# A change to a kernel

A Trainium2 kernel in Tile. Each change is traced through the code before it is run; then its result is given, and at the end why.

## The inputs

From the reference program:

~~~python
D_MODEL = 1024
BATCH = 1
SEQ = 1024
DEPTH = 1
GRID_W = 64
HEAD_DIM = 64
N_HEADS_DIL = 8
N_HEADS_NA = 8
WIDTH_DIL = N_HEADS_DIL * HEAD_DIM
WIDTH_NA = N_HEADS_NA * HEAD_DIM
DIL_PATTERNS = ((128, 1), (512, 4), (2048, 16))
QUERY_BLOCK = 64
NA_ROWS_MAX = 8
NA_COLS = 16
T5_BUCKETS = 32
T5_MAX_DISTANCE = 1024
D_FF = 2816
CONV_WIDTH = 3
RMS_EPS = 1e-6
IN_SPLITS = (WIDTH_DIL, WIDTH_DIL, WIDTH_DIL, WIDTH_NA, WIDTH_NA, WIDTH_NA, D_MODEL, D_MODEL)
IN_COLS = sum(IN_SPLITS)
kernel_name = "hybrid_dilated_neighbourhood_gated_encoder"
_drawn_inputs = setup_inputs
def setup_inputs(seed: int = 0) -> dict:
    key = jax.random.key(seed)
    ks = jax.random.split(key, 20)
    f32 = jnp.float32
    nrm = lambda k, shape, s: (jax.random.normal(k, shape, f32) * s)
    return {
        "x": nrm(ks[0], (BATCH, SEQ, D_MODEL), 1.0),
        "c": nrm(ks[1], (BATCH, D_MODEL), 1.0),
        "w_ada": nrm(ks[2], (DEPTH, D_MODEL, 6 * D_MODEL), D_MODEL ** -0.5),
        "b_ada": nrm(ks[3], (DEPTH, 6 * D_MODEL), 0.02),
        "g_mix": 1.0 + nrm(ks[4], (DEPTH, D_MODEL), 0.02),
        "w_in": nrm(ks[5], (DEPTH, D_MODEL, IN_COLS), D_MODEL ** -0.5),
        "rel_bias": nrm(ks[6], (T5_BUCKETS, N_HEADS_DIL), 0.5),
        "na_rpb": nrm(ks[7], (DEPTH, N_HEADS_NA, 2 * NA_ROWS_MAX - 1, 2 * NA_COLS - 1), 0.5),
        "w_branch_dil": nrm(ks[8], (DEPTH, WIDTH_DIL, D_MODEL), WIDTH_DIL ** -0.5),
        "w_branch_na": nrm(ks[9], (DEPTH, WIDTH_NA, D_MODEL), WIDTH_NA ** -0.5),
        "w_out": nrm(ks[10], (DEPTH, D_MODEL, D_MODEL), D_MODEL ** -0.5),
        "g_ffn": 1.0 + nrm(ks[11], (DEPTH, D_MODEL), 0.02),
        "w_up": nrm(ks[12], (DEPTH, D_MODEL, 2 * D_FF), D_MODEL ** -0.5),
        "conv_w": nrm(ks[13], (DEPTH, CONV_WIDTH, 2 * D_FF), CONV_WIDTH ** -0.5),
        "conv_b": nrm(ks[14], (DEPTH, 2 * D_FF), 0.01),
        "w_down": nrm(ks[15], (DEPTH, D_FF, D_MODEL), D_FF ** -0.5),
        "g_final": 1.0 + nrm(ks[16], (D_MODEL,), 0.02),
    }
def setup_inputs(seed=0):
    import zlib
    import numpy as np
    out = dict(_drawn_inputs(seed))
    spreads = {}
    factors = {'g_mix': 8.0, 'g_ffn': 4.053, 'conv_b': 21.502, 'g_final': 8.289}
    for name, (base, spread) in spreads.items():
        noise = np.random.default_rng([zlib.crc32(name.encode()), seed]).standard_normal(out[name].shape)
        drawn = base * np.exp(spread * noise) if base else spread * noise
        out[name] = __import__('jax').numpy.asarray(drawn.astype(out[name].dtype))
    for name, factor in factors.items():
        out[name] = (out[name] * factor).astype(out[name].dtype)
    return out
~~~

## The kernel

This version passes the check below. Parts that the changes do not touch are left out, as marked.

~~~python
import contextlib
import math
import numpy as np
import concourse.bass as bass
from concourse import mybir
FT = mybir.dt.float32
FR = mybir.dt.float32r
AF = mybir.ActivationFunctionType
OP = mybir.AluOpType
PSUM = bass.MemoryType.PSUM
DRAM = bass.MemoryType.DRAM
S = 1024
D = 1024
KT = 8
FF = 22
EPS = 1e-6
NEG = -1e30
BIG = 3.0e38
G = 3
NA_T0 = (0, 2, 6, 10)
NA_NC = (6, 8, 8, 6)
def hybrid_encoder(tc, xT, c, w_ada, small, w_in, p1_bias, p23_bias, na_bias, ln2_mult, ident, w_br, w_out,
                   w_up, w_down, out):
    nc = tc.nc
    act, dve, pool, pe, sp = nc.scalar, nc.vector, nc.gpsimd, nc.tensor, nc.sync
    const = tc.alloc_tile_pool(name="const", bufs=1)
    wpool = tc.alloc_tile_pool(name="w", bufs=2)
    dram = tc.alloc_tile_pool(name="scr", bufs=1, space=DRAM)
    def f(ap):
        return ap.bitcast(FT)
    idt = const.tile([128, 128], FT, name="idt")
    sp.dma_start(idt, ident)
    sm = const.tile([128, 248], FT, name="sm")
    cs = const.tile([128, KT], FT, name="cs")
    sp.dma_start(cs, c)
    ones = const.tile([128, 1], FT, name="ones")
    dve.memset(ones, 1.0)
    ada = const.tile([128, 48], FT, name="ada")
    am1 = const.tile([128, KT], FT, name="am1")
    am2 = const.tile([128, KT], FT, name="am2")
    b_ada, g_mix, g_ffn, g_fin = sm[:, 0:48], sm[:, 48:56], sm[:, 56:64], sm[:, 64:72]
    conv = sm[:, 72:248].rearrange("p (j m) -> p j m", j=4)
    def split(raw, hi, lo, lo_eng):
        act.activation(hi, raw, AF.Copy)
        lo_eng.tensor_tensor(lo, raw, f(hi), OP.subtract)
    def w_load(src):
        raw = wpool.tile([128, KT, 128], FT, name="wraw")
        sp.dma_start(raw, src)
        return raw
    def w_split(raw, lo_eng):
        hi = wpool.tile([128, KT, 128], FR, name="whi")
        lo = wpool.tile([128, KT, 128], FR, name="wlo")
        split(raw, hi, lo, lo_eng)
        return hi, lo
    def weights(src, lo_eng):
        return w_split(w_load(src), lo_eng)
    def product(psum, w, moving, k0=0, n=KT):
        whi, wlo = w
        for k in range(n):
            mhi, mlo = moving(k)
            pe.matmul(psum, whi[:, k0 + k], mhi, start=k == 0, stop=False)
            pe.matmul(psum, whi[:, k0 + k], mlo, start=False, stop=False)
            pe.matmul(psum, wlo[:, k0 + k], mhi, start=False, stop=k == n - 1)
    halves = [slice(0, 512), slice(512, 1024)]
    hpool = tc.alloc_tile_pool(name="h", bufs=1, side="right")
    h = {}
    ps_g = tc.alloc_tile_pool(name="psg", bufs=2, space=PSUM)
    qkpool = tc.alloc_tile_pool(name="qk", bufs=3)
    def add_sums(pcol, sq, first):
        for t in range(4):
            pe.matmul(pcol[:, t:t + 1], sq[:, t * 128:(t + 1) * 128], ones, start=first and t == 0, stop=not first and t == 3,
                      skip_group_check=True)
    def rstd_of(pcol, n):
        r = wpool.tile([128, KT], FT, name="rs", bufs=2)
        dve.tensor_scalar(r[:, :n], pcol[:, :n], 1.0 / D, EPS, OP.mult, OP.add)
        act.activation(r[:, :n], r[:, :n], AF.Sqrt)
        dve.reciprocal(r[:, :n], r[:, :n])
        return r
    def bcast(r, psum_pool, tag, n=4):
        pb = psum_pool.tile([128, 512], FT, name="pbc", tag=tag)
        for t in range(n):
            pe.transpose(pb[:, t * 128:(t + 1) * 128], r[:, t:t + 1].to_broadcast([128, 128]), idt)
        return pb
    def h_tile(dtype=FR):
        return hpool.tile([128, 512], dtype, name="h", bufs=32)
    def ada_load(j):
        wt = []
        for t in range(KT):
            wt.append(work.tile([128, 512], FT, name="wada", bufs=14))
            sp.dma_start(wt[t], w_ada[j][:, t])
        return wt
    def ada_sums(j, parts):
        pa = ps_s.tile([128, 4], FT, name="pada", bufs=1)
        for i, (w, col) in enumerate(parts):
            for m in range(4):
                pe.matmul(pa[:, m:m + 1], w[:, m * 128:(m + 1) * 128], col, start=i + m == 0,
                          stop=i == len(parts) - 1 and m == 3, skip_group_check=True)
        dve.tensor_tensor(ada[:, 4 * j:4 * j + 4], pa, b_ada[:, 4 * j:4 * j + 4], OP.add)
    def ada_rows(wt, ts, acc=None):
        for t in ts:
            if acc is None:
                acc = wt[t]
                dve.tensor_scalar(acc, acc, cs[:, t:t + 1], None, OP.mult)
            else:
                dve.scalar_tensor_tensor(acc, wt[t], cs[:, t:t + 1], acc, OP.mult, OP.add)
    def ada_rows_pool(wt):
        for t in range(3):
            act.activation(wt[t], wt[t], AF.Copy, scale=cs[:, t:t + 1])
            if t:
                pool.tensor_tensor(wt[0], wt[0], wt[t], OP.add)
    def ada_join(wt):
        dve.tensor_tensor(wt[3], wt[3], wt[0], OP.add)
    def ada_chunk(j, wt):
        ada_rows(wt, range(KT))
        ada_sums(j, [(wt[0], ones)])
    def x_load(hf):
        x = []
        for k in range(KT):
            x.append(work.tile([128, 512], FT, name="xl", bufs=1) if hf + k == KT else h_tile(FT))
            sp.dma_start(x[k], xT[k][:, halves[hf]])
        return x
    def squares(x, eng):
        accs = [work.tile([128, 512], FT, name="sq", bufs=2) for _ in range(2)]
        for k in range(KT):
            acc = accs[k // 4]
            sq = work.tile([128, 512], FT, name="mt", bufs=4) if k % 4 else acc
            act.activation(sq, x[k], AF.Square)
            if k % 4:
                eng[k // 4].tensor_tensor(acc, acc, sq, OP.add)
        pcol = ps_s.tile([128, KT], FT, name="pcol")
        add_sums(pcol, accs[0], True)
        add_sums(pcol, accs[1], False)
        return pcol
    def norm_bcast(pcol):
        pb = bcast(rstd_of(pcol, 4), ps_s, "pbc")
        bc = work.tile([128, 512], FT, name="mt", bufs=4)
        act.activation(bc, pb, AF.Copy)
        return pb, bc
    def scale_x(x, pb, bc, ks, e):
        for k in ks:
            e.tensor_tensor(x[k], x[k], pb if e is dve else bc, OP.mult)
    def modulate(x, hf, ks, lo_eng):
        for k in ks:
            a, b = am1[:, k:k + 1], ada[:, k:k + 1]
            hi, lo = h[hf, k] = h_tile(), h_tile()
            act.activation(hi, x[k], AF.Identity, bias=b, scale=a)
            t = work.tile([128, 512], FT, name="mt", bufs=4)
            dve.tensor_scalar(t, x[k], a, b, OP.mult, OP.add)
            lo_eng[k % 2].tensor_tensor(lo, t, f(hi), OP.subtract)
    def v_load(br, hv):
        return [w_load(w_in[(8, 20)[br] + 2 * hv + t]) for t in range(2)]
    def v_split(raws):
        hi = work.tile([128, KT, 256], FR, name="vwh")
        lo = work.tile([128, KT, 256], FR, name="vwl")
        for t in range(2):
            cc = slice(t * 128, t * 128 + 128)
            split(raws[t], hi[:, :, cc], lo[:, :, cc], pool)
        return hi, lo
    work = tc.alloc_tile_pool(name="start", bufs=2, reuse_waits="tile")
    ps_s = tc.alloc_tile_pool(name="psst", bufs=1, space=PSUM, reuse_waits="tile")
    sig = work.tile([128, KT], FT, name="sig", bufs=1)
    act.activation(sig, cs, AF.Sigmoid)
    dve.tensor_tensor(cs, cs, sig, OP.mult)
    def am1_part(j):
        ks = slice(4 * j, 4 * j + 4)
        dve.scalar_tensor_tensor(am1[:, ks], ada[:, 8 + 4 * j:12 + 4 * j], 1.0, g_mix[:, ks], OP.add, OP.mult)
    with tc.manual_schedule(engines={e.engine for e in (sp, act, dve, pool, pe)}):
        x = [x_load(0)]
        sp.dma_start(sm, small)
        ada_w = {j: ada_load(j) for j in (2, 0)}
        qk_raw = [w_load(w_in[0]), w_load(w_in[4])]
        ada_w.update({j: ada_load(j) for j in (3, 1)})
        pcol = squares(x[0], (dve, dve))
        ada_rows_pool(ada_w[2])
        ada_rows(ada_w[2], (3, 4))
        pb, bc = norm_bcast(pcol)
        ada_rows(ada_w[2], (5, 6), ada_w[2][3])
        ada_join(ada_w[2])
        ada_rows_pool(ada_w[0])
        scale_x(x[0], pb, bc, range(4), dve)
        scale_x(x[0], pb, bc, range(4, 8), pool)
        ada_sums(2, [(ada_w[2][3], ones), (ada_w[2][7], cs[:, 7:8])])
        am1_part(0)
        ada_rows(ada_w[0], range(3, 7))
        ada_join(ada_w[0])
        ada_rows(ada_w[0], (7,), ada_w[0][3])
        ada_sums(0, [(ada_w[0][3], ones)])
        qk_w = [w_split(r, e) for r, e in zip(qk_raw, (dve, pool))]
        modulate(x[0], 0, range(4), (dve, dve))
        for j in (3, 1):
            ada_rows_pool(ada_w[j])
            ada_rows(ada_w[j], range(3, 7))
            ada_join(ada_w[j])
            ada_sums(j, [(ada_w[j][3], ones), (ada_w[j][7], cs[:, 7:8])])
        am1_part(1)
        modulate(x[0], 0, range(4, 8), (dve, pool))
    with tc.manual_schedule(engines={sp.engine}):
        v_raw = v_load(0, 0)
        x.append(x_load(1))
        v_w = v_split(v_raw)
        pb, bc = norm_bcast(squares(x[1], (dve, pool)))
        scale_x(x[1], pb, bc, range(0, 8, 2), dve)
        scale_x(x[1], pb, bc, range(1, 8, 2), pool)
        modulate(x[1], 1, range(8), (dve, pool))
        ada_w = {j: ada_load(j) for j in (4, 5)}
    def qk_tiles(br, pr, ws=None):
        qt, kt = ((0, 4), (12, 16))[br]
        qs = [qkpool.tile([128, S], FR, name="qs") for _ in range(2)]
        ks = [qkpool.tile([128, S], FR, name="ks") for _ in range(2)]
        kl = qkpool.tile([128, S], FR, name="kl", bufs=2)
        w = ws[0] if ws else weights(w_in[qt + pr], pool)
        for hf, cols in enumerate(halves):
            p = ps_g.tile([128, 512], FT, name="pj")
            product(p, w, lambda k: h[hf, k])
            for i in range(2):
                a, b = slice(64 * i, 64 * i + 64), slice(64 - 64 * i, 128 - 64 * i)
                if br == 0:
                    parts = [(qs[i][:, cols], p)]
                else:
                    qv = qs[i].rearrange("p (c w r t) -> p r w c t", c=4, w=16, r=4)
                    pv = p.rearrange("p (r w c t) -> p r w c t", r=2, w=16, c=4)
                    parts = [(qv[:, cols.start // 256 + r], pv[:, r]) for r in range(2)]
                for d, pp in parts:
                    act.activation(d[a], pp[a], AF.Copy)
                    dve.tensor_tensor(d[b], pp[a], f(d[a]), OP.subtract)
        qb = []
        if br == 0:
            for i in range(2):
                q = qkpool.tile([128, S], FR, name="qb", bufs=2)
                for r in range(4):
                    pool.tensor_scalar(q.rearrange("p (b r j) -> p r b j", b=8, r=4)[:, r],
                                       f(qs[i][:, 256 * r:256 * r + 256]).rearrange("p (b j) -> p b j", b=8), 1.0, None,
                                       OP.mult)
                qb.append(q)
        w = ws[1] if ws else weights(w_in[kt + pr], pool)
        for hf, cols in enumerate(halves):
            p = ps_g.tile([128, 512], FT, name="pj")
            product(p, w, lambda k: h[hf, k])
            for i in range(2):
                a, b = slice(64 * i, 64 * i + 64), slice(64 - 64 * i, 128 - 64 * i)
                act.activation(ks[i][a, cols], p[a], AF.Copy, scale=0.125)
                act.activation(ks[i][b, cols], p[a], AF.Copy, scale=0.125)
                dve.scalar_tensor_tensor(kl[a, cols], p[a], 0.125, f(ks[i][a, cols]), OP.mult, OP.subtract)
        return qs, ks, kl, qb
    va_s = dram.tile([S, 512], FT, name="vas")
    va_b = dram.tile([9, 128, 512], FT, name="vab")
    vb_c = dram.tile([S, 512], FT, name="vbc")
    vb_s = [dram.tile([64 * n, 512], FT, name=f"vb{cb}") for cb, n in enumerate(NA_NC)]
    g_scr = dram.tile([16, 128, S], FT, name="gs")
    o_scr = [dram.tile([4, 128, S], FT, name=n) for n in ("oa", "ob")]
    def va_load(head, work):
        cc = slice(64 * head, 64 * head + 64)
        vr = work.tile([128, 17, 64], FT, name="vr", bufs=1)
        sp.dma_start(vr[:, 0:8], va_s.rearrange("(t p) n -> p t n", p=128)[:, :, cc])
        sp.dma_start(vr[:, 8:15], va_b[1:8].rearrange("j p n -> p j n")[:, :, cc])
        for x_, j in ((15, 0), (16, 8)):
            sp.dma_start(vr[0:64, x_], va_b[j, 0:64, cc])
        return vr
    def va_chunks(cc):
        v4 = va_s.rearrange("(r t) n -> r t n", r=4)[:, :, cc]
        for r in range(4):
            sp.dma_start(va_b[1:8, 32 * r:32 * r + 32, cc], v4[r, 16:240].rearrange("(j p) n -> j p n", p=32))
        for j, t0 in ((0, 0), (8, 240)):
            sp.dma_start(va_b[j, 0:64, cc].rearrange("(r p) n -> r p n", r=4), v4[:, t0:t0 + 16])
    def vb_load(head, work):
        cc = slice(64 * head, 64 * head + 64)
        vr = work.tile([128, 17, 64], FT, name="vr", bufs=1)
        for cb in range(4):
            n = NA_NC[cb]
            sp.dma_start(vr[:16 * n, 4 * cb:4 * cb + 4], vb_s[cb].rearrange("(g p) n -> p g n", g=4)[:, :, cc])
        return vr
    def vb_chunks(cc):
        for cb in range(4):
            t0, n = NA_T0[cb], NA_NC[cb]
            for r in range(4):
                sp.dma_start(vb_s[cb].rearrange("(w r t) n -> r w t n", r=4, t=n)[r, :, :, cc],
                             vb_c[256 * r:256 * r + 256, cc].rearrange("(w t) n -> w t n", t=16)[:, t0:t0 + n])
    qk = qk_tiles(0, 0, qk_w)
    for br in range(2):
        for hv in range(2):
            hi, lo = v_w if br + hv == 0 else v_split(v_load(br, hv))
            for st in range(8):
                p = ps_s.tile([128, 256], FT, name="pv", bufs=3)
                sc = slice(st % 4 * 128, st % 4 * 128 + 128)
                for k in range(KT):
                    hhi, hlo = (t[:, sc] for t in h[st // 4, k])
                    pe.matmul(p, hhi, hi[:, k], start=k == 0, stop=False)
                    pe.matmul(p, hhi, lo[:, k], start=False, stop=False)
                    pe.matmul(p, hlo, hi[:, k], start=False, stop=k == KT - 1)
                vs = work.tile([128, 256], FT, name="vs", bufs=3)
                act.activation(vs, p, AF.Copy)
                sp.dma_start((va_s, vb_c)[br][st * 128:st * 128 + 128, hv * 256:hv * 256 + 256], vs)
            (va_chunks, vb_chunks)[br](slice(hv * 256, hv * 256 + 256))
            for j in range(2):
                jj = 4 + 4 * br + 2 * hv + j
                ada_chunk(jj, ada_w[jj] if jj < 6 else ada_load(jj))
    dve.scalar_tensor_tensor(am2, ada[:, 32:40], 1.0, g_ffn, OP.add, OP.mult)
    work.release()
    ps_s.release()
    ps_a = tc.alloc_tile_pool(name="psa", bufs=2, space=PSUM, reuse_waits="tile")
    def finish_o(po, dst):
        act.activation(dst, po[64:128], AF.Copy)
        dve.tensor_tensor(dst, po[0:64], dst, OP.add)
    def block_chunks(b):
        lo, hi = 32 * b - 16, 32 * b + 16
        if b == 0:
            return ((16, 48), (0, 16)), 192, 192
        if b == 7:
            return ((240, 256), (208, 240)), 0, 192
        return ((lo, hi), (hi, hi + 32)), 64, 256
    def attend_dil(pr, qk, work):
        qs, ks, kl, qb = qk
        u = [work.tile([128, S], FT, name=n) for n in ("u1", "u23")]
        st = work.tile([128, 2, 4, 8], FT, name="st")
        for i in range(2):
            head = 2 * pr + i
            a = slice(64 * i, 64 * i + 64)
            k4 = ks[i].rearrange("p (r t) -> p r t", r=4)
            l4 = kl.rearrange("p (r t) -> p r t", r=4)
            bt = work.tile([128, 768], FT, name="bias", bufs=2)
            sp.dma_start(bt[:, 0:384], p1_bias[head])
            sp.dma_start(bt[:, 384:768], p23_bias[head])
            pool.tensor_tensor(bt[:, 384:768], bt[:, 384:768], lnm, OP.add)
            vr = va_load(head, work)
            vv = work.tile([128, 17, 128], FR, name="vv")
            for m, cs_ in ((128, slice(0, 15)), (64, slice(15, 17))):
                act.activation(vv[:m, cs_, 0:64], vr[:m, cs_], AF.Copy)
                pool.tensor_tensor(vv[:m, cs_, 64:128], vr[:m, cs_], f(vv[:m, cs_, 0:64]), OP.subtract)
            def softmax(d, bias, pp, mi, li):
                dve.tensor_tensor_reduce(pp, d, bias, -1.0, BIG, OP.add, OP.min, mi)
                act.activation(pp, pp, AF.Exp, bias=mi, scale=-1.0, accum_out=li)
            def split_t(pt, m=128, c0=0, c1=512, tt=None):
                th, tl = tt or (work.tile([128, 512], FR, name="th", bufs=3), work.tile([128, 512], FR, name="tl", bufs=3))
                act.activation(th[:m, c0:c1], pt[:m, c0:c1], AF.Copy)
                dve.tensor_tensor(tl[:m, c0:c1], pt[:m, c0:c1], f(th[:m, c0:c1]), OP.subtract)
                return th, tl
            for r in range(4):
                s = ps_a.tile([128, 512], FT, name="S")
                P = work.tile([128, 2, 256], FT, name="P", bufs=5)
                for g in range(2):
                    d = s[:, 256 * g:256 * g + 256]
                    qc = slice(256 * r + 128 * g, 256 * r + 128 * g + 128)
                    kc = slice(256 * r, 256 * r + 256)
                    pe.matmul(d, qs[i][:, qc], ks[i][:, kc], start=True, stop=False)
                    pe.matmul(d, qs[i][a, qc], kl[a, kc], start=False, stop=True)
                    e = 2 * r + g
                    softmax(d, bt[:, 512 - 128 * g:768 - 128 * g], P[:, g], st[:, i, 2, e:e + 1], st[:, i, 3, e:e + 1])
                pt = ps_a.tile([128, 512], FT, name="T")
                for kc in range(2):
                    for g in range(2):
                        pe.transpose(pt[:, 256 * kc + 128 * g:256 * kc + 128 * g + 128],
                                     P[:, g, 128 * kc:128 * kc + 128], idt)
                tt = split_t(pt)
                if r % 2 == 0:
                    po = ps_a.tile([128, 512], FT, name="O")
                for kc in range(2):
                    for x_, t in enumerate(tt):
                        pe.matmul(po[:, 256 * (r % 2):256 * (r % 2) + 256], vv[:, 2 * r + kc],
                                  t[:, 256 * kc:256 * kc + 256], start=kc == 0 and x_ == 0, stop=kc == 1 and x_ == 1)
                if r % 2:
                    dst = u[1][a, 256 * r - 256:256 * r + 256]
                    finish_o(po, dst)
            at = {}
            po = [None, None]
            for n, bs in enumerate(((0, 7), (1, 2), (3, 4), (5, 6))):
                s = ps_a.tile([128, 512], FT, name="S")
                P = work.tile([128, 2, 256], FT, name="P", bufs=5)
                for x_, b in enumerate(bs):
                    chunks, off, w = block_chunks(b)
                    d = s[:, 256 * x_:256 * x_ + w]
                    qc = slice(128 * b, 128 * b + 128)
                    if w == 256:
                        (t0, _), (_, t1) = chunks
                        keys = [(d, slice(t0, t1), 32)]
                    else:
                        keys = [(d[:, c:c + 4 * (t1 - t0)], slice(t0, t1), t1 - t0)
                                for c, (t0, t1) in zip((0, 4 * (chunks[0][1] - chunks[0][0])), chunks)]
                    for dd, ts, t in keys:
                        pe.matmul(dd, qb[i][:, qc], k4[:, :, ts].rearrange("p r (c t) -> p c r t", t=t), start=True,
                                  stop=False)
                        pe.matmul(dd, qb[i][a, qc], l4[a, :, ts].rearrange("p r (c t) -> p c r t", t=t), start=False,
                                  stop=True)
                    softmax(d, bt[:, off:off + w], P[:, x_, :w], st[:, i, 0, b:b + 1], st[:, i, 1, b:b + 1])
                    at[b] = P[:, x_]
                if n == 0:
                    continue
                grp = ((0, 8, 1), (2, 3), (4, 5), (6, 7))[n - 1] if n < 3 else (4, 5, 6, 7)
                for js in ([grp] if n < 3 else [(4, 5), (6, 7)]):
                    pt = ps_a.tile([128, 512], FT, name="T")
                    c0, where = 0, {}
                    for j in js:
                        where[j] = c0
                        for b in (j - 1, j):
                            if 0 <= b < 8:
                                m = 64 if j in (0, 8) else 128
                                o = {(0, 0): 128, (0, 1): 0, (7, 7): 64, (7, 8): 0}.get((b, j), 128 * (j - b))
                                pe.transpose(pt[:m, c0:c0 + 128], at[b][:, o:o + m], idt)
                                c0 += 128
                    if js[0] == 0:
                        tt = split_t(pt, 64, 0, 256)
                        split_t(pt, 128, 256, 512, tt)
                    else:
                        tt = split_t(pt)
                    for j in js:
                        m, ch = (64, 15 + j // 8) if j in (0, 8) else (128, 7 + j)
                        own_b = [b for b in (j - 1, j) if 0 <= b < 8]
                        parts = [own_b] if own_b[0] // 4 == own_b[-1] // 4 else [[own_b[0]], [own_b[1]]]
                        for part in parts:
                            z = part[0] // 4
                            fresh = po[z] is None
                            if fresh:
                                po[z] = ps_a.tile([128, 512], FT, name="O")
# ... lines 413 to 421 left out
        xs = work.tile([128, 2, 2, 8], FT, name="xs")
# ... lines 423 to 425 left out
        fa = work.tile([128, 2, 2, 8], FT, name="fa")
        fb = work.tile([128, 2, 2, 8], FT, name="fb")
        fl = work.tile([128, 2, 8], FT, name="fl")
# ... lines 429 to 438 left out
        fx = work.tile([128, 2, 8], FT, name="fx")
# ... lines 440 to 442 left out
        for g, fac in ((0, fa[:, 0]), (1, fx)):
            for z in range(2):
                fw = work.tile([128, 4, 2, 64], FT, name="P", bufs=5)
                act.activation(fw, fac[:, :, 4 * z:4 * z + 4].rearrange("p i b -> p b i")
                               .rearrange("p b (i o) -> p b i o", o=1).to_broadcast([128, 4, 2, 64]), AF.Copy)
                pt = ps_a.tile([128, 512], FT, name="T")
# ... lines 449 to 457 left out
    def attend_na(pr, qk, work):
        qs, ks, kl, qb = qk
        oT = work.tile([128, S], FT, name="u1")
        for i in range(2):
# ... lines 462 to 464 left out
            st = work.tile([128, 2, 8], FT, name="stb")
            vr = vb_load(head, work)
            vv = work.tile([128, 17, 128], FR, name="vv")
# ... lines 468 to 472 left out
            for cb in range(4):
                t0, n = NA_T0[cb], NA_NC[cb]
                kn = 48 * n
                bt = work.tile([128, 768], FT, name="bias", bufs=2)
                sp.dma_start(bt[:, :2 * kn], na_bias[head][:, col:col + 2 * kn])
                P = work.tile([128, 2, 384], FT, name="P", bufs=5)
                for R in range(2):
                    s = ps_a.tile([128, 512], FT, name="S")
# ... lines 481 to 496 left out
            for pair in ((0, 3), (1, 2)):
                m = 16 * NA_NC[pair[0]]
                t3 = []
                spots = [[(cb, 0, 0), (cb, 1, 0), (cb, 1, 1), (cb, 3, 1)] for cb in pair]
                spots.append([(pair[0], 2, 0), (pair[0], 2, 1), (pair[1], 2, 0), (pair[1], 2, 1)])
                for sp4 in spots:
                    pt = ps_a.tile([128, 512], FT, name="T")
                    for x_, (cb, g, R) in enumerate(sp4):
                        pe.transpose(pt[:m, 128 * x_:128 * x_ + 128], pn[cb][:, R, m * (g - R):m * (g - R) + m], idt)
                    th = work.tile([128, 512], FR, name="th", bufs=3)
                    tl = work.tile([128, 512], FR, name="tl", bufs=3)
                    act.activation(th[:m], pt[:m], AF.Copy)
                    dve.tensor_tensor(tl[:m], pt[:m], f(th[:m]), OP.subtract)
                    t3.append((th, tl))
                po = ps_a.tile([128, 512], FT, name="O")
                for y, cb in enumerate(pair):
# ... lines 513 to 525 left out
    def gate_tile(t, work):
        w = weights(w_in[24 + t], pool)
        for hf, cols in enumerate(halves):
            p = ps_g.tile([128, 512], FT, name="pj")
            product(p, w, lambda k: h[hf, k])
            g = work.tile([128, 512], FT, name="gs")
            act.activation(g, p, AF.Copy)
            sp.dma_start(g_scr[t][:, cols], g)
    with tc.tile_pool(name="at", bufs=2, reuse_waits="tile") as work:
        lnm = work.tile([128, 384], FT, name="lnm", bufs=1)
# ... lines 536 to 546 left out
    ps = tc.alloc_tile_pool(name="ps", bufs=1, space=PSUM, reuse_waits="tile")
    mxpool = tc.alloc_tile_pool(name="mx", bufs=1, side="right", reuse_waits="tile")
    def half_tile(dtype=FT):
        return mxpool.tile([128, 512], dtype, name="x2", bufs=16)
    def load_x(src, hf, m):
        x = half_tile()
        sp.dma_start(x, src[m][:, halves[hf]])
        return x
    x2 = [[load_x(xT, hf, m) for m in range(KT)] for hf in range(2)]
    mpool = tc.alloc_tile_pool(name="mg", bufs=1, side="right", reuse_waits="tile")
    ms = [mpool.tile([128, KT, S], FR, name=n) for n in ("mhi", "mlo")]
    def o_operands(br, tp):
        o = [tp.tile([128, 4, S], FR, name=f"o{br}{n}") for n in ("hi", "lo")]
        for hf in range(2):
            for pr in range(4):
                raw = opool.tile([128, 512], FT, name="oraw", bufs=4)
                sp.dma_start(raw, o_scr[br][pr][:, halves[hf]])
                split(raw, o[0][:, pr, halves[hf]], o[1][:, pr, halves[hf]], dve)
        return o
    opool = tc.alloc_tile_pool(name="o", bufs=1, reuse_waits="tile")
    o = [o_operands(0, opool)]
    with tc.tile_pool(name="gate", bufs=1, reuse_waits="tile") as work:
        o.append(o_operands(1, work))
        for m in range(KT):
            w = weights(w_br[m], pool)
            for hf in range(2):
                sg = []
                for br in range(2):
                    g = work.tile([128, 512], FT, name="g", bufs=4)
                    sp.dma_start(g, g_scr[8 * br + m][:, halves[hf]])
                    act.activation(g, g, AF.Sigmoid)
                    p = ps.tile([128, 512], FT, name="pj", bufs=6)
                    product(p, w, lambda k: [t[:, k, halves[hf]] for t in o[br]], 4 * br, 4)
                    dve.tensor_tensor(g, p, g, OP.mult)
                    sg.append(g)
                dve.tensor_tensor(sg[0], sg[0], sg[1], OP.add)
                split(sg[0], ms[0][:, m, halves[hf]], ms[1][:, m, halves[hf]], dve)
    opool.release()
    def operand(t, hi, lo, lo_eng):
        act.activation(hi, t, AF.Copy)
        lo_eng.tensor_tensor(lo, t, f(hi), OP.subtract)
    STEPS = (("11", "B11"), ("S2", "T2"), ("S1", "T1"), ("S3", "T3"), ("12", "B21"), ("S4", "B22"), ("22", "T4"))
    names = tuple(b for _, b in STEPS)
    def a_operands(raw, n, work, st):
# ... lines 591 to 593 left out
        def pair(src, names, hi, lo):
            split(src, hi, lo, pool)
            for i, name in enumerate(names):
                st[name] = (hi[:, i], lo[:, i])
# ... lines 598 to 600 left out
        hi, lo = (wpool.tile([128, KT, 128], FR, name=t).rearrange("p (a b) m -> p a b m", a=2)[:, :, :n]
# ... lines 602 to 604 left out
        hi, lo = (work.tile([128, 2, n, 128], FR, name=t, bufs=3) for t in ("wsh", "wsl"))
# ... lines 606 to 608 left out
        hi, lo = (work.tile([128, 2, n, 128], FR, name=t, bufs=3) for t in ("wsh", "wsl"))
# ... lines 610 to 614 left out
    def products(st, n, moving, done, seq=range(7)):
        p, c = {}, {}
        def bank(x_):
            p[x_] = ps.tile([128, 512], FT, name="pj", bufs=6)
            return p[x_]
        def tmp(x_):
            c[x_] = wide()
            return c[x_]
# ... lines 623 to 652 left out
    def reserve(tile_pool, tags):
        for name, size, bufs in tags:
            tile_pool.tile([128, size // 4], FT, name=name, bufs=bufs)
    keep = tc.alloc_tile_pool(name="keep", bufs=1, reuse_waits="tile")
    reserve(keep, (("wc", 2048, 5), ("big", 4096, 9)))
    def wide(dtype=FT):
        return keep.tile([128, 512], dtype, name="wc", bufs=5)
    def big(shape, dtype=FT):
        return keep.tile(shape, dtype, name="big", bufs=9)
    movs = {g0: {} for g0 in range(0, 9, G)}
    rest = (9, 10, 20, 21)
    def moved(n, src):
        hi, lo = ((work2 if n in ("B11", "T2", "T1", "T3") else work1).tile(
            [128, 512], FR, name=n + e, bufs=G) for e in "hl")
        operand(src, hi, lo, dve)
        return hi, lo
    def a_load(i):
        ra = big([128, S])
        sp.dma_start(ra, a_scr[i])
        return ra
    def b_operands(g0, mov):
# ... lines 674 to 682 left out
        for n, src in (("B11", 0), ("T2", 1), ("T1", None), ("T3", 0), ("B21", 2), ("B22", 3), ("T4", 2)):
            mov[n] = []
            for k in range(G):
# ... lines 686 to 688 left out
                if n == "T4":
                    dve.tensor_tensor(b21, b21, t2, OP.subtract)
                mov[n].append(moved(n, t1[k] if n == "T1" else b[k][src]))
            yield
    def end_operands(ends):
        ra = [a_load(i) for i in rest]
        yield
        yield
        spots = [(hf, i) for hf in range(2) for i in range(4)]
        for j in range(7):
            for x_, (hf, i) in enumerate(spots):
                if x_ // G == j:
                    ends[hf, i] = moved(names[j], ra[i][:, halves[hf]])
            yield
    def acc(m, hf, src):
        xx = x3[m, hf]
        dve.scalar_tensor_tensor(xx, src, ada[:, 40 + m:41 + m], xx, OP.mult, OP.add)
    jobs = [(g0, q) for g0 in range(0, 9, G) for q in range(4)]
    def down_load(g0, q):
        raw = []
        for i in range(2):
            r = wpool.tile([128, KT, 128], FT, name="wraw").rearrange("p (a b) m -> p a b m", a=2)[:, :, :G]
            sp.dma_start(r, w_down[q + 4 * i].rearrange("p (a b) m -> p a b m", a=2)[:, :, g0:g0 + G])
            raw.append(r)
        return raw
    oppool = tc.alloc_tile_pool(name="ops", bufs=1, reuse_waits="tile")
    ops = {n: [oppool.tile([128, 4, 512], FR, name=n + e) for e in ("hi", "lo")] for n in ("B21", "B11")}
    x_scr = dram.tile([KT, 128, S], FT, name="xs")
    a_scr = dram.tile([FF, 128, S], FT, name="as")
# ... lines 718 to 720 left out
    def shifted(src, b, hi, lo):
        act.activation(hi, src, AF.Identity, bias=b)
        dve.scalar_tensor_tensor(lo, src, b, f(hi), OP.add, OP.subtract)
    def out_tile(hf, m, sqa, scaled):
        cols = halves[hf]
        w = weights(w_out[m], dve)
        p = ps.tile([128, 512], FT, name="pj", bufs=6)
# ... lines 728 to 737 left out
    def up_load(t):
        raw = []
        for i in range(2):
            r = big([128, KT, 128]) if t % 2 else wpool.tile([128, KT, 128], FT, name="wraw")
            sp.dma_start(r, w_up[t + FF * i])
            raw.append(r.rearrange("p (a b) m -> p a b m", a=2))
        return raw
    raw = [big([128, 2, 512]) for _ in range(4)]
# ... lines 746 to 749 left out
    pcol = ps.tile([128, KT], FT, name="pcol")
    add_sums(pcol, sqa, True)
    add_sums(pcol, sq, False)
    bc = bcast(rstd_of(pcol, 4), ps, "pbc")
    for k in range(KT):
        dve.tensor_tensor(m1[k], m1[k], bc, OP.mult)
        hi, lo = ops[("B11", "B21")[k // 4]]
        shifted(m1[k], shift2[:, k:k + 1], hi[:, k % 4], lo[:, k % 4])
    m2 = []
    sqa = wide()
    for m in range(KT - 1):
        m2.append(half_tile())
        out_tile(1, m, sqa, m2[m])
    sts = [{} for _ in range(FF)]
    late_mm = contextlib.ExitStack()
    late_mm.enter_context(tc.manual_schedule(engines={pe.engine}))
    m2.append(half_tile())
    sq = out_tile(1, KT - 1, sqa, m2[KT - 1])
    mpool.release()
    oppool2 = tc.alloc_tile_pool(name="ops2", bufs=1, side="right", reuse_waits="tile")
    for n in ("T2", "T1", "T3"):
        ops[n] = [oppool2.tile([128, 4, 512], FR, name=n + e) for e in ("hi", "lo")]
    late = {n: [] for n in ("B22", "T4")}
    with tc.tile_pool(name="up", bufs=2, reuse_waits="tile") as work:
        def conv_in(y, t, hf, src):
            act.activation(y[:, halves[hf]], src, AF.Identity, bias=conv[:, 3, t:t + 1], scale=conv[:, 1, t:t + 1])
        def conv_taps(y, t, ph):
            w0, w2 = conv[:, 0, t:t + 1], conv[:, 2, t:t + 1]
            def tap(dst, src, wt):
                dve.scalar_tensor_tensor(y[:, dst], src, wt, y[:, dst], OP.mult, OP.add)
            tap(slice(256, 768), ph[0], w0)
            tap(slice(768, 1024), ph[1][:, 0:256], w0)
            tap(slice(1, 256), ph[1][:, 256:511], w0)
            tap(slice(0, 256), ph[0][:, 256:512], w2)
            tap(slice(256, 768), ph[1], w2)
            tap(slice(768, 1023), ph[0][:, 1:256], w2)
# ... lines 786 to 811 left out
        def advance(g):
            for j in g:
                if j >= 0:
                    return j
        pcol = ps.tile([128, KT], FT, name="pcol")
# ... lines 817 to 819 left out
        advance(gens[0])
        bc = bcast(rstd_of(pcol, 4), ps, "pbc")
        advance(gens[1])
        advance(gens[0])
# ... lines 824 to 826 left out
        def t_scale(k):
            for i in (k, 4 + k):
                dve.tensor_tensor(m2[i], m2[i], bc, OP.mult)
        def t_diffs(k):
            dve.tensor_tensor(m1[k], m2[k], m1[k], OP.subtract)
            dve.tensor_tensor(t2[k], m2[4 + k], m1[k], OP.subtract)
        def t_split(n, k, src, b):
            shifted(src, b, ops[n][0][:, k], ops[n][1][:, k])
        with tc.manual_schedule(engines={act.engine, dve.engine, pool.engine}):
            for k in range(5):
                if k < 4:
# ... lines 838 to 847 left out
            for k in range(4):
                late["B22"].append((half_tile(FR), half_tile(FR)))
                shifted(m2[4 + k], shift2[:, 4 + k:5 + k], *late["B22"][k])
            for k in range(4):
                late["T4"].append((half_tile(FR), half_tile(FR)))
                operand(m1[4 + k], *late["T4"][k], pool)
        for g in gens:
            advance(g)
        late_mm.close()
        for t in range(FF):
# ... lines 858 to 865 left out
            for j in gens[t] if t < 2 else up_products(t, sts[t]):
# ... lines 867 to 873 left out
                if t == FF - 1 and j == 3:
                    oppool2.release()
                    work2 = tc.alloc_tile_pool(name="down2", bufs=1, side="right", reuse_waits="tile")
# ... lines 877 to 885 left out
    work1 = tc.alloc_tile_pool(name="down", bufs=1, reuse_waits="tile")
# ... lines 887 to 905 left out
    for hf in range(2):
        cols = halves[hf]
        for m in range(KT):
            raw = wpool.tile([128, KT, 128], FT, name="wraw")
            sp.dma_start(raw[:, :4].rearrange("p (a b) m -> p a b m", a=2),
                         w_down[m].rearrange("p (a b) m -> p a b m", a=2)[:, :, 9:11])
            whi = wpool.tile([128, KT, 128], FR, name="whi")
            wlo = wpool.tile([128, KT, 128], FR, name="wlo")
            split(raw[:, :4], whi[:, :4], wlo[:, :4], dve)
            p = ps.tile([128, 512], FT, name="pj", bufs=6)
# ... lines 916 to 927 left out
        pcol = ps.tile([128, KT], FT, name="pcol")
        add_sums(pcol, sqa, True)
        add_sums(pcol, sq, False)
        bc = bcast(rstd_of(pcol, 4), ps, "pbc")
        for m in range(KT):
            xx = x3[m, hf]
            dve.scalar_tensor_tensor(xx, xx, g_fin[:, m:m + 1], bc, OP.mult, OP.mult)
            sp.dma_start(out[m][:, cols], xx)
    for p in (work2, mxpool, work1, keep, ps, dram, wpool, const):
        p.release()
_POS = np.array([4 * t + r for r in range(4) for t in range(256)])
def _bucket(rel):
    n, exact = 16, 8
    a = np.abs(rel)
    af = np.maximum(a, 1).astype(np.float32)
    large = exact + (np.log(af / np.float32(exact)) / np.float32(math.log(1024 / exact))
                     * np.float32(n - exact)).astype(np.int32)
    large = np.minimum(large, n - 1)
    return np.where(rel > 0, n, 0) + np.where(a < exact, a, large)
def _p1_index():
    p = np.arange(128)[:, None]
    def window(u0, u1):
        r, u = np.divmod(np.arange(4 * (u1 - u0)), u1 - u0)
        rel = 4 * (u0 + u - 16 - p % 32) + r - p // 32
        return np.where(np.abs(rel) <= 64, _bucket(rel), 32)
    return np.concatenate([window(32, 48), window(0, 32), window(32, 64), window(16, 32)], axis=1)
def _p23_index():
    p, u = np.arange(128)[:, None], np.arange(384)[None, :]
    dt = u - 128 - p
    near, far = np.abs(dt) <= 64, dt % 4 == 0
    return np.where(near | far, _bucket(4 * dt), 32), np.where(near & far, math.log(2.0), 0.0).astype(np.float32)
def _na_index():
    parts = []
    p = np.arange(128)[:, None]
    for cb in range(4):
        n = NA_NC[cb]
        for R in range(2):
# ... lines 965 to 969 left out
            idx = np.clip(kr - qr + 7, 0, 14) * 31 + np.clip(kc - qc, -15, 15) + 15
            parts.append(np.where(ok, idx, 15 * 31))
    return np.concatenate(parts, axis=1)
def _rows(w):
    k, n = w.shape[0] // 128, w.shape[1] // 128
    return w.reshape(k, 128, n, 128).transpose(2, 1, 0, 3)
def _cols(v):
    return v.reshape(-1, 128).T
# ... lines 978 to 1000 left out
def kernel(**inputs):
# ... lines 1002 to 1007 left out
    args = {k: nc.dram_tensor(k, v.shape, mybir.dt.from_np(v.dtype), kind="ExternalInput").ap()
            for k, v in arrays.items()}
    out = nc.dram_tensor("out", (KT, 128, S), FT, kind="ExternalOutput").ap()
    with tile.TileContext(nc, schedule_with_timeline_sim=True) as tc:
        hybrid_encoder(tc, *args.values(), out)
    r = run_bass_kernel_spmd(nc, [arrays], core_ids=[0])
# ... lines 1014 to 1018 left out
~~~

## The check

Each version is built for the chip and then run in the instruction-level simulator with its race detector on. The run must end, and the outputs must be finite and agree with the reference within bounds. A version can fail by a data race, a semaphore race, a deadlock, NaN or inf, wrong values, a read of memory that it has not written, or a refusal by the build. The simulator fills memory that was never written with NaN and refuses most reads of bytes that still belong to an earlier tile. Tile gives a tile its slot at its first write; tiles of one tag take their slots in the order in which the code first writes them, while other ready work may be reordered; a deadlock over slots is found when the kernel is built.

## Change 1, to the kernel above

~~~diff
--- before.py
+++ after.py
@@ -179,30 +179,34 @@
         ada_rows_pool(ada_w[0])
         scale_x(x[0], pb, bc, range(4), dve)
         scale_x(x[0], pb, bc, range(4, 8), pool)
+        ada_rows(ada_w[0], range(3, 7))
         ada_sums(2, [(ada_w[2][3], ones), (ada_w[2][7], cs[:, 7:8])])
         am1_part(0)
-        ada_rows(ada_w[0], range(3, 7))
         ada_join(ada_w[0])
         ada_rows(ada_w[0], (7,), ada_w[0][3])
+        qk_w = [w_split(r, e) for r, e in zip(qk_raw, (dve, pool))]
         ada_sums(0, [(ada_w[0][3], ones)])
-        qk_w = [w_split(r, e) for r, e in zip(qk_raw, (dve, pool))]
-        modulate(x[0], 0, range(4), (dve, dve))
-        for j in (3, 1):
-            ada_rows_pool(ada_w[j])
-            ada_rows(ada_w[j], range(3, 7))
-            ada_join(ada_w[j])
-            ada_sums(j, [(ada_w[j][3], ones), (ada_w[j][7], cs[:, 7:8])])
+        modulate(x[0], 0, range(0, 2), (dve, pool))
+        ada_rows_pool(ada_w[3])
+        ada_rows(ada_w[3], (3, 4))
+        modulate(x[0], 0, range(2, 4), (dve, pool))
+        ada_rows(ada_w[3], (5, 6), ada_w[3][3])
+        ada_join(ada_w[3])
+        ada_rows_pool(ada_w[1])
+        ada_rows(ada_w[1], range(3, 7))
+        ada_sums(3, [(ada_w[3][3], ones), (ada_w[3][7], cs[:, 7:8])])
         am1_part(1)
+        ada_join(ada_w[1])
+        ada_sums(1, [(ada_w[1][3], ones), (ada_w[1][7], cs[:, 7:8])])
         modulate(x[0], 0, range(4, 8), (dve, pool))
-    with tc.manual_schedule(engines={sp.engine}):
         v_raw = v_load(0, 0)
         x.append(x_load(1))
-        v_w = v_split(v_raw)
-        pb, bc = norm_bcast(squares(x[1], (dve, pool)))
-        scale_x(x[1], pb, bc, range(0, 8, 2), dve)
-        scale_x(x[1], pb, bc, range(1, 8, 2), pool)
-        modulate(x[1], 1, range(8), (dve, pool))
-        ada_w = {j: ada_load(j) for j in (4, 5)}
+    v_w = v_split(v_raw)
+    pb, bc = norm_bcast(squares(x[1], (dve, pool)))
+    scale_x(x[1], pb, bc, range(0, 8, 2), dve)
+    scale_x(x[1], pb, bc, range(1, 8, 2), pool)
+    modulate(x[1], 1, range(8), (dve, pool))
+    ada_w = {j: ada_load(j) for j in (4, 5)}
     def qk_tiles(br, pr, ws=None):
         qt, kt = ((0, 4), (12, 16))[br]
         qs = [qkpool.tile([128, S], FR, name="qs") for _ in range(2)]
~~~

### Trace

1. Hunk contents, in order.
 - `ada_rows(ada_w[0], range(3, 7))` moves above `ada_sums(2, ...)` and `am1_part(0)`: DVE order, tag `wada` (14 slots).
 - `qk_w = [w_split(...)]` moves above `ada_sums(0, ...)`: DVE order; tags `wraw`, `whi`, `wlo`.
 - `modulate(x[0], 0, range(4), (dve, dve))` becomes two calls, 0..1 and 2..3, with `(dve, pool)`: tags `h` (32) and `mt` (4).
 - The loop `for j in (3, 1)` is unrolled and interleaved with those calls; chunk 3's rows are cut into (3, 4) and (5, 6). PSUM tag `pada` (1 slot).
 - `v_load` and `x_load(1)` join the first manual block; the rest of the second block loses its SP manual order. Tags `wraw`, `h`, `xl`, `wada`.

2. Are the adaLN sums still complete? Chunk 3: `ada_rows_pool(ada_w[3])` scales tiles 0, 1, 2 and folds them into tile 0. `ada_rows(ada_w[3], (3, 4))` starts with `acc = wt[t]`, tile 3, and adds tile 4. The call with `(5, 6), ada_w[3][3]` passes tile 3 as `acc`. `ada_join` adds tile 0 into 3, and `ada_sums` adds tile 7 through `cs[:, 7:8]`. All eight tiles count once. Chunk 1: 0..2 by Pool, 3..6 by DVE, join, 7 on PE. Chunk 0: 0..2, 3..6, join, then `(7,)` onto tile 3, then `ones`. Its parts keep their relative order.

3. Are `am1` and `ada` written before they are read? `ada_sums(j)` writes `ada[:, 4j:4j+4]`. `am1_part(0)` reads columns 8:12, which chunk 2 writes just above. `modulate` for k = 0..3 reads `am1[:, 0:4]` and `ada[:, 0:4]`, from `am1_part(0)` and `ada_sums(0)`. `am1_part(1)` reads columns 12:16, written by `ada_sums(3)` one line earlier; its new place before `ada_sums(1)` needs nothing of chunk 1. `modulate(..., range(4, 8))` needs `am1[:, 4:8]` and `ada[:, 4:8]`; `ada_sums(1)` stands directly above it. Every reader has its writer earlier in the code.

4. Can the 14 `wada` slots jam under the manual order? The SP loads number 32 tiles: chunk 2 is 0..7, chunk 0 is 8..15, chunk 3 is 16..23, chunk 1 is 24..31. Tile n ≥ 14 needs n − 13 releases.
 - First wait: tile 14 (`ada_w[0][6]`) needs one release and tile 15 two. Pool's adds release `ada_w[2][1]` and `[2]`, and these need only loads already issued. So the moved DVE rows over 3..6 of chunk 0 get tile 6 even though they now precede `ada_sums(2)`.
 - Middle: tile 20 (`ada_w[3][4]`) needs seven. Chunk 2 gives 0, 1, 2, 4, 5, 6 before its sum and 3, 7 after the PE sum; chunk 0 gives all eight by the end of `ada_sums(0)`. The DVE rows on it come later.
 - Tile 29 (`ada_w[1][5]`) needs sixteen: exactly chunks 2 and 0 in full.
 - Last: tiles 30 and 31 need one and two releases from chunk 3. `ada_rows(ada_w[1], range(3, 7))` reads tile 30, and `ada_sums(3)` now comes after it, so chunk 3's tiles 3 and 7 are still held. Does that close a cycle? No: tiles 1 and 2 leave with Pool's adds, tiles 4, 5, 6 with the DVE rows, and tile 0 with `ada_join(ada_w[3])`, all earlier on those queues. Six releases cover the two needed.

5. Is there a cycle between engine queues? DVE: rows 0, sum 2, `am1`, join 0, row 7, qk lo, sum 0, modulate 0..1, rows 3 (3, 4), modulate 2..3, rows (5, 6), join 3, rows 1, sum 3, `am1`, join 1, sum 1, modulate 4..7. ACT: qk hi, hi 0..1, chunk 3 scales, hi 2..3, chunk 1 scales, hi 4..7. Pool: second qk lo, lo of k = 1, chunk 3 adds, lo of 3, chunk 1 adds, lo of 5 and 7. Join 3 waits on Pool's chunk 3 adds, which follow lo 1; lo 1 wants `t` and hi 1, both earlier. Join 1 waits on chunk 1 adds, which follow lo 3, whose `t` the DVE wrote before join 3. The qk split waits only for `qk_raw`, which SP issues after tile 15. Every edge points backwards in the code.

6. Do the `mt` slots suffice? `bc` holds one until Pool's `scale_x(..., range(4, 8), pool)` ends, which precedes all modulates on Pool. Then t0, t1, t2, t3 can take four slots; t0 and t2 are freed by DVE's own lo. t4 takes a freed slot; t1 and t3 leave with Pool's lo, which step 5 shows can run. At the last trip t7 finds a slot as well, since t4 and t6 are DVE's.

7. Is the new Pool operation legal? `lo_eng[k % 2].tensor_tensor(lo, t, f(hi), OP.subtract)` has SBUF inputs and output. The Trainium skill's PSUM page bars GpSimd from PSUM; none of these is PSUM. All operands start at partition 0 with 128 rows.

8. Does the `pada` bank stay safe? Each `ada_sums` takes a new `pa` in the one slot; the DVE add reads it before the next chunk's matmul can have the slot. Order 2, 0, 3, 1 is the same on PE and DVE, so sum 1's matmul waits only for sum 3's add, which stands before join 1.

9. Does the moved `v_load` / `x_load(1)` block SP? `v_raw` needs both `wraw` slots, freed by the two qk splits; no split waits for a later SP load. `h` use: 8 of x0, 16 of hi/lo, 7 of x1 makes 31 of 32, and the eighth x1 tile uses `xl`. No wait arises even before x0 is freed. The second `modulate` starts with 32 − 16 − 7 = 9 free, takes two and returns one per k: at k = 6 three are free, at k = 7 two are free and both are used. It fits exactly.

10. What does losing the second block's SP order remove? It ordered `v_load`, `x_load(1)`, `ada_load(4)`, `ada_load(5)` on SP. The first two keep manual order; the `wada` loads keep tag order. The last two tiles of chunk 5 wait for chunk 4's rows in `ada_chunk`, which need only chunk 4's loads, `cs`, and DVE. Data waits come from tile dependencies, not from the block, so no ordering of bytes is lost. Other SP work, such as the `vs` stores, may pass those waiting loads.

11. Lines left out (`attend_dil`, `up_products` and others) are untouched; `v_w`, `ada_w`, `qk_w` and `h` reach later code under the same names.

12. Weighing: no printed line yields a lost value, a stale read or a cycle. The riskiest new access is the DVE read of `ada_w[1][6]` while chunk 3's sum is still pending; `ada_join(ada_w[3])` above it, with the Pool adds and rows before it, closes it with six releases against two needed. The remaining risk is a build-time slot deadlock in the automatic part. The forecast is a pass.

Verdict before the run: it passes the check (chance of passing: 90 in 100).

### Result

The version passed the check.

## Why change 1 passed

A near version deadlocked:

~~~text
DeadlockException: Deadlock detected!
Tile wada_174 (needed by I-175, InstDMACopy from kernel.py::90) is waiting for a slot of tag 'wada' (without tag= or offset=, a tile's tag is its name) of pool 'start' (bufs=14); all of that tag's slots are held by wada_146, wada_148, wada_150, wada_152, wada_154, wada_156, wada_158, wada_160, wada_162, wada_164, wada_166, wada_168, wada_170, wada_172.
If the tiles on a line above must be live at the same time, raise bufs= for their tag or give some of them another tag.
  line 1015, in kernel: with tile.TileContext(nc, schedule_with_timeline_sim=True) as tc:
~~~

From that version to this one:

~~~diff
--- before.py
+++ after.py
@@ -171,6 +171,4 @@
         qk_raw = [w_load(w_in[0]), w_load(w_in[4])]
         ada_w.update({j: ada_load(j) for j in (3, 1)})
-        v_raw = v_load(0, 0)
-        x.append(x_load(1))
         pcol = squares(x[0], (dve, dve))
         ada_rows_pool(ada_w[2])
@@ -202,4 +200,6 @@
         ada_sums(1, [(ada_w[1][3], ones), (ada_w[1][7], cs[:, 7:8])])
         modulate(x[0], 0, range(4, 8), (dve, pool))
+        v_raw = v_load(0, 0)
+        x.append(x_load(1))
     v_w = v_split(v_raw)
     pb, bc = norm_bcast(squares(x[1], (dve, pool)))
~~~

The place most easily broken is the order of first writes under tag `h`. `x_load(1)` takes seven `h` tiles through `h_tile(FT)`, and `modulate` takes two per k. Tiles of one tag are first written in code order: that is the check's stated rule, and it decides the case.

This version puts `x.append(x_load(1))` after `modulate(x[0], 0, range(4, 8), (dve, pool))`, so no `hi` or `lo` of the first half waits for those loads.

The near version put it right after `ada_w.update({j: ada_load(j) for j in (3, 1)})`. There, the first `hi` must follow seven x loads, which stand on SP behind the last `wada` loads. Chunk 1's seventh tile needs a slot of chunk 3. Chunk 3's first release comes from `ada_rows_pool(ada_w[3])`, queued on ACT behind the first `hi`, or from `ada_rows(ada_w[3], (3, 4))`, queued on DVE behind the first `lo`, which reads that `hi`. That closes a cycle.

The message fits: the fourteen holders are likely `ada_w[3][0..7]` and `ada_w[1][0..5]`, and wada_174 is likely `ada_w[1][6]`. It names neither the chunks nor `h`. Reading wada_174 as chunk 0's seventh tile is unlikely: its release needs no `h` tile beyond the eight of `x[0]`, and that wait also stands in the passing version.

On a chip. No chip run of this version is shown, and a pass in the simulator leaves that open.

The trace in hindsight. The forecast was right. Step 4 came closest: it found tile 30 waiting on chunk 3, the wait at which the near version likely stopped. Step 9 met the moved `x_load(1)` but closed it by count, "31 of 32". The near version has the same count; what matters is that those seven tiles come after modulate's sixteen in tag order, which no step says.

False step: step 8, "waits only for sum 3's add". Sum 1's matmul also waits for `ada_join(ada_w[1])`, which writes the `ada_w[1][3]` it reads; no cycle follows. Step 5 lists no SP queue, so its "Every edge points backwards in the code" does not hold for the slot waits of step 4, where a load waits for users written after it.

The result settles step 12's doubt about a build-time slot deadlock. Step 11 rests on left-out lines.

To carry over. When loads move within a block whose engine queues are kept in code order, check for each tag they fill which later tiles must now be written after them, and whether the queue ahead of the loads waits on work queued behind those tiles' writers; a slot count alone does not show it.
